# A change to a kernel

A Trainium2 kernel in raw Bass. Each change is traced through the code before it is run; then its result is given, and at the end why.

## The inputs

From the reference program:

~~~python
D_MODEL = 1024
BATCH = 1
SEQ = 1024
DEPTH = 1
DEC_BATCH = 8
DEC_SEQ = 1
PAST_LEN = 8192
PAGE_SIZE = 128
N_MEM = 256
D_MIX = D_MODEL
D_CONV = D_MIX // 2
D_GLA = D_MIX - D_CONV
CONV_W = 31
GLA_HEADS = 4
GLA_DK = D_GLA // 2 // GLA_HEADS
GLA_DV = D_GLA // GLA_HEADS
GLA_RANK = 16
GLA_TAU = 16.0
GLA_CHUNK = 16
XA_HEADS = 4
XA_HD = D_MODEL // XA_HEADS
D_FF = 4 * D_MODEL
EPS = 1e-6
D_IN = 2 * D_CONV + 2 * GLA_HEADS * GLA_DK + GLA_HEADS * GLA_DV + D_GLA + GLA_RANK
kernel_name = 'hybrid_conformer_gla_xattn_decoder_step'
_drawn_inputs = setup_inputs
def setup_inputs(seed: int = 0) -> dict:
    key = jax.random.key(seed)
    ks = jax.random.split(key, 32)
    f32 = jnp.float32
    def nrm(k, shape, scale):
        return scale * jax.random.normal(k, shape, f32)
    return {
        'x_prompt': nrm(ks[0], (BATCH, SEQ, D_MODEL), 1.0),
        'x_sample': nrm(ks[1], (DEC_BATCH, DEC_SEQ, D_MODEL), 1.0),
        'cache_conv': nrm(ks[2], (DEPTH, DEC_BATCH, CONV_W - 1, D_CONV), 0.5),
        'state_gla': nrm(ks[3], (DEPTH, DEC_BATCH, GLA_HEADS, GLA_DK, GLA_DV), 1.0),
        'cache_mem_k': nrm(ks[4], (DEPTH, DEC_BATCH, N_MEM, XA_HEADS, XA_HD), 1.0),
        'cache_mem_v': nrm(ks[5], (DEPTH, DEC_BATCH, N_MEM, XA_HEADS, XA_HD), 1.0),
        'mem_prompt': nrm(ks[6], (BATCH, N_MEM, D_MODEL), 1.0),
        'norm_mix_g': 1.0 + nrm(ks[7], (DEPTH, D_MODEL), 0.02),
        'w_in': nrm(ks[8], (DEPTH, D_MODEL, D_IN), D_MODEL ** -0.5),
        'w_alpha': nrm(ks[9], (DEPTH, GLA_RANK, GLA_HEADS * GLA_DK), GLA_RANK ** -0.5),
        'b_alpha': nrm(ks[10], (DEPTH, GLA_HEADS * GLA_DK), 0.1),
        'w_dw': nrm(ks[11], (DEPTH, CONV_W, D_CONV), CONV_W ** -0.5),
        'b_dw': nrm(ks[12], (DEPTH, D_CONV), 0.02),
        'conv_ln_g': 1.0 + nrm(ks[13], (DEPTH, D_CONV), 0.02),
        'conv_ln_b': nrm(ks[14], (DEPTH, D_CONV), 0.02),
        'gla_norm_g': 1.0 + nrm(ks[15], (DEPTH, GLA_DV), 0.02),
        'w_out': nrm(ks[16], (DEPTH, D_MIX, D_MODEL), D_MIX ** -0.5),
        'norm_xa_g': 1.0 + nrm(ks[17], (DEPTH, D_MODEL), 0.02),
        'mem_norm_g': 1.0 + nrm(ks[18], (DEPTH, D_MODEL), 0.02),
        'w_xq': nrm(ks[19], (DEPTH, D_MODEL, D_MODEL), D_MODEL ** -0.5),
        'w_xk': nrm(ks[20], (DEPTH, D_MODEL, D_MODEL), D_MODEL ** -0.5),
        'w_xv': nrm(ks[21], (DEPTH, D_MODEL, D_MODEL), D_MODEL ** -0.5),
        'w_xo': nrm(ks[22], (DEPTH, D_MODEL, D_MODEL), D_MODEL ** -0.5),
        'norm_ffn_g': 1.0 + nrm(ks[23], (DEPTH, D_MODEL), 0.02),
        'w_up': nrm(ks[24], (DEPTH, D_MODEL, D_FF), D_MODEL ** -0.5),
        'w_down': nrm(ks[25], (DEPTH, D_FF, D_MODEL), D_FF ** -0.5),
        'final_g': 1.0 + nrm(ks[26], (D_MODEL,), 0.02),
    }
def setup_inputs(seed=0):
    import zlib
    import numpy as np
    out = dict(_drawn_inputs(seed))
    spreads = {}
    factors = {'b_dw': 3.599,
     'conv_ln_g': 5.849,
     'conv_ln_b': 7.665,
     'gla_norm_g': 6.857,
     'norm_xa_g': 8.0,
     'mem_norm_g': 2.897,
     'norm_ffn_g': 3.363,
     'final_g': 2.745}
    for name, (base, spread) in spreads.items():
        noise = np.random.default_rng([zlib.crc32(name.encode()), seed]).standard_normal(out[name].shape)
        drawn = base * np.exp(spread * noise) if base else spread * noise
        out[name] = __import__('jax').numpy.asarray(drawn.astype(out[name].dtype))
    for name, factor in factors.items():
        out[name] = (out[name] * factor).astype(out[name].dtype)
    return out
~~~

## The kernel

This version passes the check below. Parts that the changes do not touch are left out, as marked.

~~~python
from contextlib import ExitStack
import concourse.bass as bass
from concourse import mybir
F32 = mybir.dt.float32
F32R = mybir.dt.float32r
I8 = mybir.dt.int8
ALU = mybir.AluOpType
ACT = mybir.ActivationFunctionType
AX = mybir.AxisListType.X
P = 128
D = 1024
KT = D // P
SEQ = 1024
NS = 8
T = NS + SEQ
NB = 3
CB = T // NB
MEM = 256
EPS = 1e-6
DC = 512
CT = DC // P
CW = 31
H = 4
# ... lines 24 to 27 left out
C = 128
NC_ = SEQ // C
# ... lines 30 to 45 left out
assert len(ORDER) == T_OUT
N_UNITS = 2 * (len(LEVELS) + 1)
UNIT_PLACE = [(I_V + u // 2, 1 + u % 2) for u in range(N_UNITS - 2)] + [(I_R + 3, 0), (I_R + 3, 1)]
LAST_BLOCK = NB - 1
END_BLOCKS = [(0, NS + 3 * P), (NS + 3 * P, 3 * P), (NS + 6 * P, 2 * P)]
END_GROUPS = [None, [NS + P * i for i in (3, 4, 5)], [NS + P * i for i in (6, 7)]]
END_ROOT = [None, 0, 3]
SLOTS = {}
for _g in range(4):
    SLOTS.setdefault((PLACE["kv", 9 + 2 * _g] + (1, 1, 2, 1)[_g], LAST_BLOCK), []).append(("mv", _g))
for _j in range(2 * NB):
    SLOTS.setdefault((T_IN + I_C, 1), []).append(("z", _j))
for _m in range(4):
    for _g in range(3):
        SLOTS.setdefault((PLACE["in", I_V + _m + 1], _g), []).append(("v", _m, _g))
for _u, (_i, _b) in enumerate(UNIT_PLACE):
# ... lines 62 to 69 stand in the diff
for _h in range(H):
    UNITS += [("s", _h, _p) for _p in range(4)]
    if _h < 2:
        UNITS.append(("k", _h, 0))
UNITS += [("k", 2, 0), ("k", 3, 0)]
UNIT_AT = {u: n for n, u in enumerate(UNITS)}
EXPS = [0]
for _u in UNITS:
    EXPS.append(EXPS[-1] + (2 if _u[0] == "s" else 1))
TAPS = [(m, w) for m in range(CT) for w in range(CW) if m < CT - 1 or w >= POOL_TAPS]
G_MEM, G_MIX, G_XA, G_FF, G_FIN = 0, 8, 16, 24, 32
P_BDW, P_LNG, P_LNB, P_GLAG, P_BAL = 40, 44, 48, 52, 53
P_WDW = 55
NPAR = P_WDW + CT * CW
def build(nc, a, o):
    names = ExitStack()
    with names:
        base = (nc.sbuf_base + 31) // 32 * 32
        def at(name, offset, shape, dt=F32):
            return nc.alloc_sbuf_tensor_at(name, shape, dt, offset=base + offset)
        def sem(name):
            return names.enter_context(nc.semaphore(name))
# ... lines 92 to 110 left out
        ones = at("ones", o1 + 512, [P, P])
# ... lines 112 to 132 left out
        o_sm = o_r + H * T * 4
# ... lines 134 to 140 left out
        r_t = at("r_t", o_u, [P, H, CW - 1 + SEQ])
# ... lines 142 to 146 left out
        w_more = at("w_more", o_u, [P, 2, KT, P])
        x_in = at("x_in", o_y, [P, KT, T])
        m_op = at("m_op", o_v, [P, KT, 2, MEM], F32R)
        m_raw = at("m_raw", o_r, [P, KT, MEM])
        mvt = at("mvt", o_r + 2 * T * 4, [P, 2, 2, MEM])
        m_out = at("m_out", o_r + 3 * T * 4, [P, 2, 2, MEM])
        msq = at("msq", o_z, [P, KT, MEM])
        tap_terms = at("tap_terms", o_v, [P, 3, SEQ])
        acc_split = at("acc_split", o_tmp, [P, 2, T], F32R)
        ones_high = at("ones_high", o2 - MEM * 4, [P, P], F32R)
        smp_prod = rstd[:, 0:NS * CW]
        v_feat = [conv_in[:, 0, 0:T], conv_in[:, 1, 0:T]]
        ln_sum = rstd[:, :]
        ln_sq = [tmp[:, 0, :], conv_in[:, 3, 0:T], tmp[:, 0, :]]
        sc_t = at("sc_t", o_r, [P, 2, NC_, 2, C])
# ... lines 162 to 168 stand in the diff
        o_strip = walpha_mask
        o_sample = small[:, 160:192]
        sample_norm = small[:, 80:112]
        vb = [acc[:, 0:NS * DV], at("vb1", o_cs, [P, NS * DV])]
        ox = o1 + SPLIT
        k_op = at("k_op", ox, [P, 2, 2, 2, MEM], F32R)
        v_op = at("v_op", ox + 8192, [P, 2, 2, 2, MEM], F32R)
        ex = at("ex", ox + 16384, [P, NC_, MEM])
        ex_smp = at("ex_smp", ox + 24576, [P, H, MEM])
        qzs = at("qzs", ox + 28672, [P, 2, 2, NS, 33])
        assert 28672 + 2 * 2 * NS * 33 * 4 <= KT * T * 4
        cache_a = [at(f"cache_a{i}", (4 + 2 * i) * 2 * T * 4, [P, NS, 2 * MEM]) for i in range(2)]
        cache_b = [at(f"cache_b{i}", o1 + 16384 * i, [P, NS, 2 * MEM]) for i in range(4)]
        key_slot = lambda h: cache_a[h] if h < 2 else cache_b[h - 2]
        value_slot = lambda h: (h + 2) % 4
        o_smp = at("o_smp", o_acc, [P, D])
        pz = at("pz", o_tmp, [P, 2, 2, NS, 33])
        PS = [names.enter_context(nc.psum_tensor(f"ps{i}", [P, NB, 512], F32)) for i in range(2)]
# ... lines 187 to 207 left out
        conv_low = sem("conv_low")
# ... lines 209 to 213 left out
        ones_ready = sem("ones_ready")
# ... lines 215 to 252 left out
        conv_normed = sem("conv_normed")
        conv_silu = sem("conv_silu")
        scores_zeroed = sem("scores_zeroed")
        chunk_kv = sem("chunk_kv")
        decays_ready = sem("decays_ready")
        state_ready = sem("state_ready")
        gla_out = sem("gla_out")
        sample_kq_ready = sem("sample_kq_ready")
        q_strip_zeroed = sem("q_strip_zeroed")
        q_strip_ready = sem("q_strip_ready")
        v_spilled = sem("v_spilled")
        v_broadcast = sem("v_broadcast")
        sample_kv = sem("sample_kv")
        sample_state = sem("sample_state")
        sample_out_read = sem("sample_out_read")
        sample_squared = sem("sample_squared")
# ... lines 269 to 274 stand in the diff
        x_reloaded = [sem("x_reloaded0"), sem("x_reloaded1"), sem("x_reloaded2")]
        x_spilled = sem("x_spilled")
        q_block_done = sem("q_block_done")
        q_evicted = sem("q_evicted")
        q_high = sem("q_high")
        q_low = sem("q_low")
        k_raw_loaded = sem("k_raw_loaded")
        v_raw_loaded = sem("v_raw_loaded")
        k_high_done = sem("k_high_done")
        k_low_done = sem("k_low_done")
        v_high_done = sem("v_high_done")
        v_low_done = sem("v_low_done")
        scores_ready = sem("scores_ready")
        max_ready = sem("max_ready")
        exp_ready = sem("exp_ready")
        probs_ready = sem("probs_ready")
# ... lines 291 to 322 left out
        NR = NC_ // 2
        def round_cols(t3, r, par_):
            return t3[:, :, NS + 2 * C * r:NS + 2 * C * (r + 1)].rearrange("p (a b) n -> p a b n", b=2)[:, :, par_, :]
        def by_head(v):
            return v.rearrange("p (h s) -> p h s", h=H)
# ... lines 328 to 339 left out
        def wait_read(eng, name):
            _, b, n = misc(name)
            eng.wait_ge(misc_free[b], n + 1)
# ... lines 343 to 370 left out
        go_bank = [[PS[1][:, 0, :], PS[1][:, 1, :]], [PS[1][:, 2, :], PS[0][:, 2, :]]]
# ... lines 372 to 376 left out
        def _(sp):
            sp.dma_start(par[:, :], a["par"]).then_inc(params_loaded, 16)
            def load_w(t, slot, wait=True):
# ... lines 380 to 385 left out
                dst = raw(t) if isinstance(t, int) else w_raw[:, slot, :, :]
                sp.dma_start(dst, src).then_inc(w_loaded[t % 4 if early else slot], 16)
# ... lines 388 to 403 left out
            for t in range(4, T_XO + 3):
# ... lines 405 to 426 left out
                if t == T_OUT + 2:
                    sp.wait_ge(v_spilled, 16)
                    wait_full(sp, ("unit", N_UNITS - 1, 1))
                    for pair in range(2):
                        for par_ in range(2):
                            h = 2 * pair + par_
                            sp.dma_start(vb[pair][DK * par_:DK * (par_ + 1), :].rearrange("p (s v) -> p s v", s=NS),
                                         v_spill[:, h * DV:(h + 1) * DV].unsqueeze(0).broadcast_to([DK, NS, DV])
                                         ).then_inc(v_broadcast, 16)
                    wait_full(sp, ("kt", 3))
# ... lines 437 to 439 left out
                    sp.wait_ge(gla_square, 2 * NR)
# ... lines 441 to 443 left out
                    sp.wait_ge(gla_gated, H)
# ... lines 445 to 459 left out
                for h in range(1, H):
# ... lines 461 to 497 left out
        def _(gp):
# ... lines 499 to 505 left out
            link(gp.memset(ones[:, :], 1.0))
            link(gp.affine_select(out=ident[:, :], in_=ident[:, :], compare_op=ALU.not_equal, fill=1.0,
# ... lines 508 to 510 left out
            def masks():
# ... lines 512 to 514 left out
                link(gp.affine_select(out=even, in_=even, compare_op=ALU.is_equal, fill=0.0,
                                      base=0, pattern=[[-2, C // 2], [0, 1]], channel_multiplier=1))
                for l, s in enumerate(LEVELS):
                    even, odd = even_odd(mask[:, l + 1, :], s)
                    link(gp.memset(even, 0))
                    nb = C // (2 * s)
                    link(gp.affine_select(out=odd, in_=odd, compare_op=ALU.is_ge, fill=0.0,
                                          base=0, pattern=[[-2 * s, nb], [0, s]], channel_multiplier=1))
                    link(gp.affine_select(out=odd, in_=odd, compare_op=ALU.is_ge, fill=0.0,
# ... lines 524 to 532 left out
            def tap_adds(w0, w1):
                dst = conv_y[:, CT - 1, NS:T]
                for w in range(w0, w1):
# ... lines 536 to 538 left out
                    gp.tensor_tensor(dst, dst, tap_terms[:, w % 3, :], ALU.add).then_inc(tap_added, 1)
            def decay_tree():
                gp.wait_ge(a_ready, 1)
                for s in LEVELS:
# ... lines 543 to 547 left out
                    if s < C // 2:
                        o_ = 2 * SEQ - 2 * SEQ // s
                        dst = a_products[:, o_:o_ + SEQ // s].rearrange("p (a n) -> p a n", a=2)
                    else:
                        dst = small[:, 0:16].rearrange("p (a c) -> p a c", a=2)
                    link(gp.tensor_tensor(dst, v[:, :, :, 0], v[:, :, :, 1], ALU.mult))
                gp.engine_nop().then_inc(tree_ready, 1)
            def lo(t, slot):
# ... lines 556 to 560 left out
                for k in (0, KT // 2):
                    part = slice(k, k + KT // 2)
                    src = raw(t)[:, part, :] if isinstance(t, int) else w_raw[:, slot, part, :]
                    gp.tensor_tensor(split(t, slot)[:, 1, part, :], src,
                                     split(t, slot)[:, 0, part, :].bitcast(F32), ALU.subtract).then_inc(w_low_done, 1)
# ... lines 566 to 595 left out
            for par_ in range(2):
                rows = slice(DK * par_, DK * (par_ + 1))
                link(gp.tensor_copy(q_strip[rows, :, :, 6 + par_], q_t[rows, :, 0:NS]))
                link(gp.tensor_tensor(qd_strip[rows, :, :, 6 + par_], q_t[rows, :, 0:NS],
# ... lines 600 to 606 left out
            for m in range(CT):
                gp.wait_ge(operand_high, 16 + m + 1)
                gp.tensor_tensor(a_op[:, m, 1, :], conv_y[:, m, :], a_op[:, m, 0, :].bitcast(F32), ALU.subtract).then_inc(conv_low, 1)
            wait_full(gp, ("smp", 0))
# ... lines 611 to 624 left out
        def _(act):
# ... lines 626 to 631 left out
            def w_high(t, slot, count=None):
# ... lines 633 to 644 left out
                act.activation(split(t, slot)[:, 0, :, :], src, ACT.Copy).then_inc(w_high_done, 1)
            def acc_high(need):
                act.wait_ge(squares_summed, need)
                act.activation(acc_split[:, 0, :], acc[:, :], ACT.Copy).then_inc(acc_high_done, 1)
# ... lines 649 to 661 left out
            for k in range(KT):
                if k % 4 == 0:
                    act.wait_ge(m_part[k // 4], 16)
                act.activation(m_op[:, k, 0, :], m_raw[:, k, :], ACT.Copy,
# ... lines 666 to 668 left out
            act.activation(msq[:, :, :], m_raw[:, :, :], ACT.Square).then_inc(square_done, 1)
# ... lines 670 to 674 left out
            def square(src, dst_first, j, n0):
                if j == 0:
                    act.activation(acc[:, :], src, ACT.Square).then_inc(square_done, 1)
                else:
                    if j >= 3:
                        act.wait_ge(squares_summed, n0 + j - 1)
                    act.activation(tmp[:, j % 2, :], src, ACT.Square).then_inc(square_done, 1)
            def square_x(k):
                if k % 2 == 0:
                    act.wait_ge(x_part[k // 2], 16)
                if k == 0:
                    act.activation(pcols(1), cols(x_in[:, 0, :]), ACT.Square).then_inc(square_done, 1)
# ... lines 687 to 693 left out
            def x_high(k):
# ... lines 695 to 697 left out
                act.activation(a_op[:, k, 0, :], x_in[:, k, :], ACT.Copy).then_inc(operand_high, 1)
            def read(name, src, dst, **kw):
                bank, b, _ = misc(name)
                wait_full(act, name)
                act.activation(dst, src(bank), ACT.Copy, **kw).then_inc(misc_free[b], 1)
# ... lines 703 to 739 left out
            def evict(i, b):
# ... lines 741 to 745 left out
                if 0 <= ic < 8 and ic % 2 == 0:
                    m = ic // 2
                    if b == 0:
# ... lines 749 to 751 left out
                        act.activation(conv_smp[:, m, :, CW - 1], bank[:, 0:NS], ACT.Copy).then_inc(sample_value_read, 1)
                        act.activation(conv_in[:, m, CW - 1:CW - 1 + CB - NS], bank[:, NS:CB], ACT.Copy).then_inc(signal, 1)
                    else:
                        c0 = CW - 1 - NS + b * CB
                        act.activation(conv_in[:, m, c0:c0 + CB], bank, ACT.Copy).then_inc(signal, 1)
# ... lines 757 to 761 left out
                elif i == I_A:
                    act.activation(a_lr[:, cols_], bank, ACT.Copy).then_inc(signal, 1)
                elif i < I_Q:
                    if i == I_K and b == 0:
                        act.wait_ge(operand_low, 16)
                    act.activation(k_t[:, i - I_K, cols_], bank, ACT.Copy).then_inc(signal, 1)
                elif i < I_V:
                    act.activation(q_t[:, i - I_Q, cols_], bank, ACT.Copy, scale=DK ** -0.5).then_inc(signal, 1)
                elif i < I_R:
# ... lines 771 to 776 left out
                    act.activation(v_feat[m % 2][:, cols_], bank, ACT.Copy).then_inc(signal, 1)
# ... lines 778 to 793 left out
            def v_read(m, g):
# ... lines 795 to 797 left out
                if g < 2:
                    src = PS[1][:, 2, :].rearrange("p (c n) -> p c n", c=4)
                    dst = v_tok[:, 4 * g:4 * g + 4, m * P:(m + 1) * P]
                else:
                    src = PS[1][0:NS, 2, 0:P]
                    dst = v_smp[:, m * P:(m + 1) * P]
                act.activation(dst, src, ACT.Copy).then_inc(v_read_done, 1)
            def scaled_tap(w):
# ... lines 806 to 815 left out
                act.activation(tap_terms[:, w % 3, :], src, ACT.Copy, scale=t_).then_inc(tap_scaled, 1)
            def q_copy(u):
# ... lines 818 to 826 left out
                for par_ in range(2):
                    rows = slice(DK * par_, DK * (par_ + 1))
                    dst = qz[pair][rows, :].rearrange("p (c a n s) -> p c a n s", c=NC_, a=2, s=s_)[:, :, par_, :, :]
                    src = even_odd(q_t[rows, pair, NS:T], s_)[0 if l == 0 else 1].rearrange("p (c n) s -> p c n s", c=NC_)
                    act.activation(dst, src, ACT.Copy).then_inc(q_copied, 1)
            def block_select(u):
                l, pair, s = unit(u)
                for g in range(2):
                    bank, b, _ = misc(("unit", u, g))
                    wait_full(act, ("unit", u, g))
                    dst = sc_t[:, pair, 4 * g:4 * g + 4, :, :].rearrange("p c a (n e s) -> p (c a) n e s", e=2, s=s)
                    src = bank[:, :].rearrange("p (x n s) -> p x n s", x=8, s=s)
                    for n_ in range(C // (2 * s)):
                        rows = slice(2 * s * n_, 2 * s * n_ + s)
                        ins = act.activation(dst[rows, :, n_, 1, :], src[rows, :, n_, :], ACT.Copy)
                        if n_ == C // (2 * s) - 1:
# ... lines 843 to 849 left out
            def key_read(g):
                read(("kt", g), lambda b: b[:, :].rearrange("p (c a n) -> p c a n", c=2, a=2), k_in[:, 2 * g:2 * g + 2, :, :])
            for i in range(N_IN):
                for b in range(NB):
# ... lines 854 to 871 left out
                    if (i, b) == (I_C + 1, 0):
# ... lines 873 to 875 left out
                        act.activation(small[:, 16:32].rearrange("p (a s) -> p a s", a=2), la[:, :, 0:NS],
                                       ACT.Copy).then_inc(decays_ready, 1)
# ... lines 878 to 890 left out
                    if (i, b) in ((I_R + 2, 1), (I_R + 2, 2)):
                        for m in ((0, 1, 2), (3,))[b - 1]:
                            act.wait_ge(centered, m + 1)
                            if m == 3:
                                act.wait_ge(centered_summed, 2)
                            act.activation(ln_sum if m == 0 else ln_sq[m - 1], conv_y[:, m, :], ACT.Square).then_inc(centered_square, 1)
                    if (i, b) == (I_R + 3, 1):
                        act.activation(small[:, 130:131], small[:, 128:129], ACT.Ln)
                        act.wait_ge(var_ready, 1)
                        link(act.activation(cols(ln_sum), pcols(1), ACT.Ln, bias=small[:, 128:129], scale=1.0 / DC))
                        act.activation(pcols(1), cols(ln_sum), ACT.Exp, scale=-0.5).then_inc(ln_scale_ready, 1)
            def silu(m):
                act.wait_ge(conv_normed, m + 1)
                act.activation(conv_y[:, m, :], conv_y[:, m, :], ACT.Silu, bias=par[:, P_LNB + m:P_LNB + m + 1],
                               scale=par[:, P_LNG + m:P_LNG + m + 1]).then_inc(conv_silu, 1)
            def conv_high(m):
                act.wait_ge(conv_silu, m + 1)
                act.activation(a_op[:, m, 0, :], conv_y[:, m, :], ACT.Copy).then_inc(operand_high, 1)
# ... lines 909 to 916 stand in the diff
                    wait_full(act, ("sum", r, pair))
                    act.activation(sc_t[:, pair, 2 * r:2 * r + 2, :, :], bank[:, :].rearrange("p (b c n) -> p c b n", b=2, n=C),
                                   ACT.Ln, bias=small[:, 128:129], scale=1.0 / DV).then_inc(misc_free[b], 1)
            act.activation(ones_high[:, :], ones[:, :], ACT.Copy).then_inc(ones_ready, 1)
            silu(0)
            silu(1)
            key_read(2)
            key_read(3)
            silu(2)
            silu(3)
            act.wait_ge(tile_done, T_OUT)
            square_round(0)
            for m in range(CT):
                conv_high(m)
            square_round(1)
# ... lines 932 to 947 stand in the diff
                act.activation(rows, rows, ACT.Exp, scale=-0.5).then_inc(gla_rstd, 1)
            act.wait_ge(sample_gated, 2)
            for h in range(H):
                act.wait_ge(gla_gated, h + 1)
                act.activation(a_op[:, CT + h, 0, :], r_t[:, h, 0:T], ACT.Copy).then_inc(operand_high, 1)
            act.wait_ge(gla_states_stored, 32)
            def residual_tile(t, m, gain, n_op, n_sq):
                act.wait_ge(ps_free, t + 1)
                if gain is not None:
                    act.activation(b_op[:, m, 0, :], x_res[:, m, :], ACT.Copy,
                                   scale=par[:, gain + m:gain + m + 1]).then_inc(operand_high, 1)
                square(x_res[:, m, :], None, m, n_sq)
                if t not in (T_OUT, T_XO):
                    w_high(t + 2, (t + 2) % 2)
            w_high(T_OUT + 2, T_OUT % 2)
# ... lines 963 to 966 left out
            def key_high(h):
# ... lines 968 to 972 left out
                act.activation(k_op[:, h % 2, 0, :, :], k_raw[:, :, :], ACT.Copy).then_inc(k_high_done, 1)
            def value_high(h):
# ... lines 975 to 977 left out
                act.activation(v_op[:, h % 2, 0, :, :], v_raw[:, :, :], ACT.Copy).then_inc(v_high_done, 1)
            def q_top(n, b):
# ... lines 980 to 983 left out
                act.activation(a_op[:, n, 0, c_], tmp[:, n % 2, c_], ACT.Copy).then_inc(q_high, 1)
            def exps(n):
# ... lines 986 to 990 left out
                for i in range(2 if kind == "s" else 1):
                    dst = ex[:, 2 * p + i, :] if kind == "s" else ex_smp[:, h, :]
                    act.activation(dst, M[n % 2][:, i * MEM:(i + 1) * MEM], ACT.Exp, bias=small[:, 32 + col + i:33 + col + i],
# ... lines 994 to 997 left out
            def pt_round(h, u):
# ... lines 999 to 1002 left out
                act.activation(pt_cols(h, 0), PS[1][:, 0:2, :], ACT.Copy).then_inc(pt_high, 1)
            def attn_round(h, u):
                for d in range(2):
                    act.wait_ge(attn_out, 4 * h + (d + 1 if u == 0 else 4))
                    act.activation(a_op[:, 2 * h + d, 0, NS + 512 * u:NS + 512 * (u + 1)], PS[1][:, d, :],
                                   ACT.Copy).then_inc(attn_high, 1)
# ... lines 1009 to 1050 left out
            act.wait_ge(sample_attn_turned, H)
            act.activation(a_op[:, :, 0, 0:NS], M[1][:, 64:128].rearrange("p (k s) -> p k s", s=NS),
                           ACT.Copy).then_inc(sample_attn_high, 1)
# ... lines 1054 to 1058 left out
            def up(t, j, m, count):
                act.wait_ge(ps_free, t + 1)
                act.activation(tmp[:, j, :], tmp[:, j, :], ACT.Square).then_inc(scalar_step, 1)
                act.wait_ge(scalar_step, n_up0 + count + 1)
                dst = a_op[:, bass.ds(m, 1), 0, :].rearrange("p a n -> p (a n)")
                act.activation(dst, tmp[:, j, :], ACT.Copy).then_inc(hidden_high, 1)
# ... lines 1065 to 1082 left out
            def final_gain(x, m):
                return act.activation(x, x, ACT.Copy, scale=par[:, G_FIN + m:G_FIN + m + 1])
# ... lines 1085 to 1094 left out
            for b, (c0, w) in enumerate(END_BLOCKS):
                for j, m in enumerate((KT - 2, KT - 1)):
# ... lines 1097 to 1099 left out
                    act.activation(tmp[:, j, c0:c0 + w], x_res[:, m, c0:c0 + w], ACT.Square).then_inc(end_square, 1)
# ... lines 1101 to 1112 left out
        def _(pe):
# ... lines 1114 to 1132 left out
            def sums(need, n_sums, width=None):
                pe.wait_ge(squares_summed, need)
                for j, (c0, w) in enumerate(ALL if width is None else [(0, width)]):
                    if j >= 2:
                        pe.wait_ge(sums_read, n_sums + j - 1)
                    pe.matmul(M[j % 2][:, 0:w], ones[:, :], acc[:, c0:c0 + w], start=True, stop=True).then_inc(sums_ready, 1)
            def split_sums(n, n_sums, blocks=range(NB)):
                pe.wait_ge(ones_ready, 1)
                pe.wait_ge(acc_low_done, n)
                for j in blocks:
# ... lines 1143 to 1145 left out
                    pe.matmul(M[j % 2][:, 0:w], ones_high[:, :], acc_split[:, 0, c0:c0 + w], start=True, stop=False)
                    pe.matmul(M[j % 2][:, 0:w], ones_high[:, :], acc_split[:, 1, c0:c0 + w], start=False, stop=True).then_inc(sums_ready, 1)
            def fill(name, ops):
                bank, b, n = misc(name)
                if n >= 1:
                    pe.wait_ge(misc_free[b], n)
                ops(bank).then_inc(misc_full[b], 1)
            def mv_turn(g):
                def ops(bank):
                    for j in range(2):
                        for mt in range(2):
                            last = pe.transpose(bank[:, (2 * mt + j) * P:(2 * mt + j + 1) * P],
                                                mvt[:, g % 2, j, mt * P:(mt + 1) * P], ident[:, :])
                    return last
                pe.wait_ge(ps_free, PLACE["kv", 9 + 2 * g] + 1)
                fill(("mv", g), ops)
            def z_product(j):
                pair, b = divmod(j, NB)
                fill(("z", j), lambda bank: pe.matmul(bank[:, 0:CB], walpha[:, pair * P:(pair + 1) * P],
                                                      a_lr[:, b * CB:(b + 1) * CB], start=True, stop=True))
            def v_turn(m, g):
# ... lines 1167 to 1171 left out
                else:
                    for j in range(4):
                        c = 4 * g + j
                        last = pe.transpose(bank[:, j * P:(j + 1) * P], src[:, NS + C * c:NS + C * (c + 1)], ident[:, :])
                last.then_inc(v_turned, 1)
            def channel_sum(signal):
                for b in range(NB):
                    last = pe.matmul(PS[1][:, b, 0:CB], ones[:, :], ln_sum[:, b * CB:(b + 1) * CB], start=True, stop=True)
                last.then_inc(signal, 1)
            def unit_scores(u, g):
                l, pair, s = unit(u)
                def ops(bank):
                    for j in range(4):
                        c = 4 * g + j
                        last = pe.matmul(bank[:, j * C:(j + 1) * C], k_t[:, pair, NS + C * c:NS + C * (c + 1)],
                                         qz[pair][:, C * c:C * (c + 1)], start=True, stop=True)
                    return last
# ... lines 1189 to 1194 left out
                fill(("unit", u, g), ops)
            def key_turn(g):
                def ops(bank):
                    for j in range(4):
                        c, pair = 2 * g + j // 2, j % 2
                        last = pe.transpose(bank[:, j * P:(j + 1) * P], k_t[:, pair, NS + C * c:NS + C * (c + 1)], ident[:, :])
                    return last
                fill(("kt", g), ops)
# ... lines 1203 to 1230 left out
            def x_sums():
                pe.wait_ge(squares_summed, 1 + KT)
                for b in range(NB):
                    pe.matmul(PS[1][:, b, 0:CB], ones[:, :], acc[:, b * CB:(b + 1) * CB], start=True, stop=True).then_inc(sums_ready, 1)
# ... lines 1235 to 1291 left out
            def chunk_sum(c):
                if c % 2 == 0:
                    wait_read(pe, ("kt", c // 2))
                if c >= 2:
                    pe.wait_ge(state_ready, 2 * (c - 1))
                for h in range(H):
# ... lines 1298 to 1301 left out
            def outputs(r):
                if r == 1:
                    pe.wait_ge(ps_free, T_OUT)
                if r >= 2:
                    pe.wait_ge(gla_square, 2 * (r - 1))
                parts = [(j, 2 * r + j % 2, j // 2, par_) for j in range(4) for par_ in range(2)]
                for j, c, pair, par_ in parts:
                    h = 2 * pair + par_
                    last = pe.matmul(go_bank[r % 2][par_][:, j * C:(j + 1) * C], v_tok[:, c, h * DV:(h + 1) * DV],
                                     sc_t[:, pair, c, par_, :], start=(j == 0), stop=False)
                pe.wait_ge(state_ready, 2 * (2 * r + 1))
                for j, c, pair, par_ in parts:
                    if c >= 1:
                        p0 = DK * par_
                        last = pe.matmul(go_bank[r % 2][par_][:, j * C:(j + 1) * C], state[p0:p0 + DK, c - 1, pair, :],
                                         q_t[p0:p0 + DK, pair, NS + C * c:NS + C * (c + 1)], start=False, stop=(j == 3))
# ... lines 1318 to 1327 stand in the diff
                    for pair in range(2):
                        for g in range(2):
                            for j in range(4):
                                s, w0 = 4 * g + j, 6 - 2 * (2 * pair + g)
                                last = pe.matmul(bank[32 * j:32 * j + 32, 0:DV], strip[:, pair, s, w0:w0 + 32],
                                                 values(pair)[:, s * DV:(s + 1) * DV], start=(first and pair == 0 and g == 0),
                                                 stop=(not first and pair == 1 and g == 1))
                return last
            pe.wait_ge(block_read, 2 * N_IN)
            chunk_sum(0)
            chunk_sum(1)
            key_turn(2)
            key_turn(3)
            for g in range(2):
                wait_read(pe, ("unit", N_UNITS - 1, g))
            pe.wait_ge(q_updated, 16)
            pe.wait_ge(conv_normed, CT)
            outputs(0)
# ... lines 1346 to 1366 stand in the diff
                pe.wait_ge(gla_low, k - CT + 1)
            t = T_OUT
# ... lines 1369 to 1374 stand in the diff
            tile_product(t + 1, (t + 1) % 2, a_op, ALL, wait_conv, range(0, CT))
            for t, ks in ((T_OUT, range(CT, CT + 1)), (T_OUT + 1, range(CT, CT + 1)),
                          (T_OUT, range(CT + 1, KT)), (T_OUT + 1, range(CT + 1, KT))):
                tile_product(t, t % 2, a_op, ALL, wait_gla, ks)
            for m in range(2, KT):
                t = T_OUT + m
                tile_product(t, t % 2, a_op, ALL, no_wait)
            sel = ident[:, :].rearrange("p (j r) -> p r j", r=32)[:, 0:2, :]
            def scores(n):
                kind, h, p = UNITS[n]
                bank = M[n % 2]
                if n == 0:
                    pe.wait_ge(sums_read, 7)
                if n >= 2:
                    pe.wait_ge(exp_ready, EXPS[n - 1])
                if kind == "s":
# ... lines 1391 to 1393 left out
                    for i in range(2):
                        c0 = NS + C * (2 * p + i)
                        for k in range(2):
                            for j, (qp, kp) in enumerate(((0, 0), (0, 1), (1, 0))):
                                last = pe.matmul(bank[:, i * MEM:(i + 1) * MEM], a_op[:, 2 * h + k, qp, c0:c0 + C],
# ... lines 1399 to 1416 left out
            def turn(h, u):
# ... lines 1418 to 1424 left out
                for mt in range(2):
                    for j in range(4):
                        last = pe.transpose(PS[1][:, mt, j * C:(j + 1) * C], ex[:, 4 * u + j, mt * P:(mt + 1) * P], ident[:, :])
# ... lines 1428 to 1459 left out
            def sample_back(h):
                pe.wait_ge(sample_attn_read, h + 1)
                pe.wait_ge(sample_probs_placed, H)
# ... lines 1463 to 1603 left out
            def end_sum_wide():
                c0, w = END_BLOCKS[0]
                pe.wait_ge(squares_summed, 25 + KT - 2 + 2)
                pe.matmul(M[0][:, 0:w], ones[:, :], acc[:, c0:c0 + w], start=True, stop=True).then_inc(sums_ready, 1)
# ... lines 1608 to 1622 left out
            for j, c0 in enumerate(END_GROUPS[1]):
                last = pe.matmul(M[1][:, j:j + 1], acc[:, c0:c0 + P], ones[:, 0:1], start=(j == 0), stop=(j == 2))
# ... lines 1625 to 1631 left out
            for j, c0 in enumerate(END_GROUPS[2]):
                pe.matmul(M[0][:, j:j + 1], acc[:, c0:c0 + P], ones[:, 0:1], start=(j == 0), stop=False)
            pe.wait_ge(end_square, 6)
            for j, c0 in enumerate(END_GROUPS[2]):
                last = pe.matmul(M[0][:, j:j + 1], tmp[:, 1, c0:c0 + P], ones[:, 0:1], start=False, stop=(j == 1))
# ... lines 1637 to 1639 left out
        def _(dve):
# ... lines 1641 to 1647 left out
            def low(dst, src, gain, hi, sem_, need):
                dve.wait_ge(sem_, need)
                if gain is None:
                    return dve.tensor_tensor(dst, src, hi.bitcast(F32), ALU.subtract)
                return dve.scalar_tensor_tensor(out=dst, in0=src, scalar=gain, in1=hi.bitcast(F32),
                                                op0=ALU.mult, op1=ALU.subtract)
            def first_low(k0):
                part = slice(k0, k0 + KT // 2)
                dve.tensor_tensor(w_split[:, 0, 1, part, :], w_raw[:, 0, part, :], w_split[:, 0, 0, part, :].bitcast(F32),
                                  ALU.subtract).then_inc(w_low_done, 1)
# ... lines 1658 to 1666 left out
            def kv_evac(g):
# ... lines 1668 to 1670 left out
                if g < 4:
                    dst = m_out[:, g % 2, :, :]
                    if g >= 2:
                        dve.wait_ge(mem_kv_stored[g % 2], 16)
                else:
                    dst = mvt[:, g % 2, :, :]
                    if g >= 6:
                        wait_full(dve, ("mv", g - 6))
                dve.tensor_tensor(dst, kv_pair(g), m_rstd[:, :].unsqueeze(1).broadcast_to([P, 2, MEM]), ALU.mult).then_inc(ps_free, 2)
            def add_square(k):
# ... lines 1681 to 1687 left out
                dst = pcols(1) if k < KT - 1 else cols(acc[:, :])
                dve.tensor_tensor(dst, pcols(1), cols(tmp[:, k % 2, :]), ALU.add).then_inc(squares_summed, 1)
# ... lines 1690 to 1774 left out
            def level_select(u, g):
# ... lines 1776 to 1781 left out
                if u == N_UNITS - 1:
                    dst = sc_t[0:s, pair, 4 * g:4 * g + 4, :, :].rearrange("p c a (e s) -> p (c a) e s", e=2)[:, :, 1, :]
                    src = bank[0:s, :].rearrange("p (x s) -> p x s", x=8)
                    dve.tensor_copy(dst, src).then_inc(misc_free[b], 1)
                    return
                dst = sc_t[:, pair, 4 * g:4 * g + 4, :, :].rearrange("p c a (n e s) -> p (c a) n e s", e=2, s=s_)
                e = 0 if l == 0 else 1
                mk = even_odd(mask[:, l, :], s_)[e].unsqueeze(1).broadcast_to([P, 8, C // (2 * s_), s_])
                dve.copy_predicated(dst[:, :, :, e, :], mk, bank[:, :].rearrange("p (x n s) -> p x n s", x=8, s=s_)).then_inc(misc_free[b], 1)
# ... lines 1791 to 1799 left out
            dve.scalar_tensor_tensor(out=la[:, :, :], in0=la[:, :, :], scalar=0.0, in1=lnz[:, :, :],
                                     op0=ALU.min, op1=ALU.subtract).then_inc(log_a_ready, 1)
# ... lines 1802 to 1839 left out
                            dve.wait_ge(decays_ready, 1)
                            dve.wait_ge(q_updated, 16)
                        dve.tensor_copy(state[:, 0, pair, :], kvp).then_inc(state_ready, 1)
                    else:
                        if pair == 0:
                            dve.wait_ge(state_ready, 2 * c)
                        dve.scalar_tensor_tensor(out=state[:, c, pair, :], in0=state[:, c - 1, pair, :],
                                                 scalar=small[:, pair * NC_ + c:pair * NC_ + c + 1], in1=kvp,
                                                 op0=ALU.mult, op1=ALU.add).then_inc(state_ready, 1)
            def gate_round(r):
                if r == 0:
                    for h in range(H):
                        wait_in_tile(dve, I_R + h)
                dve.wait_ge(gla_out, r + 1)
                for par_ in range(2):
# ... lines 1855 to 1860 stand in the diff
            state_after(2)
            state_after(3)
# ... lines 1863 to 1874 stand in the diff
            for pair in range(2):
                src = bank[:, 0:P].rearrange("p (j x a g b) -> p a g j x b", j=4, a=2, g=2, b=2, x=4)[:, pair, :, :, 0, :]
                dst = o_sample[:, 16 * pair:16 * pair + 16].rearrange("p (b g j) -> p g j b", b=2, g=2)
# ... lines 1878 to 1883 stand in the diff
            dve.wait_ge(sample_gated, 1)
            dve.wait_ge(sample_rstd, 1)
            dve.tensor_tensor(r4, r4, by_head(sample_norm), ALU.mult).then_inc(sample_gated, 1)
            def gate(h):
                dve.wait_ge(gla_rstd, h + 1)
                dve.wait_ge(gla_products, 2 * NR)
                r3 = r_t[:, h, NS:T].rearrange("p (c n) -> p c n", n=C)
                dve.tensor_tensor(r3, r3, sc_t[:, h // 2, :, h % 2, :], ALU.mult).then_inc(gla_gated, 1)
            def gla_rest(h):
                low(a_op[:, CT + h, 1, :], r_t[:, h, 0:T], None, a_op[:, CT + h, 0, :], operand_high, 21 + h).then_inc(gla_low, 1)
            gate(0)
            gate(1)
            gla_rest(0)
            gate(2)
            gla_rest(1)
# ... lines 1899 to 1901 left out
            def acc_low(n):
                dve.wait_ge(acc_high_done, n)
                dve.tensor_tensor(acc_split[:, 1, :], acc[:, :], acc_split[:, 0, :].bitcast(F32), ALU.subtract).then_inc(acc_low_done, 1)
# ... lines 1905 to 1920 left out
            def key_low(h):
                dve.wait_ge(k_high_done, h + 1)
                dve.tensor_tensor(k_op[:, h % 2, 1, :, :], k_raw[:, :, :], k_op[:, h % 2, 0, :, :].bitcast(F32),
                                  ALU.subtract).then_inc(k_low_done, 1)
            def value_low(h):
                dve.wait_ge(v_high_done, h + 1)
                dve.tensor_tensor(v_op[:, h % 2, 1, :, :], v_raw[:, :, :], v_op[:, h % 2, 0, :, :].bitcast(F32),
                                  ALU.subtract).then_inc(v_low_done, 1)
# ... lines 1929 to 1951 left out
            def pt_rest(h, u):
                dve.wait_ge(pt_high, 2 * h + u + 1)
                dve.tensor_tensor(pt_cols(h, 1), PS[1][:, 0:2, :], pt_cols(h, 0).bitcast(F32), ALU.subtract).then_inc(pt_low, 1)
            def attn_rest(h, u):
                for d in range(2):
                    dve.wait_ge(attn_high, 4 * h + 2 * u + d + 1)
                    c0 = NS + 512 * u
                    dve.tensor_tensor(a_op[:, 2 * h + d, 1, c0:c0 + 512], PS[1][:, d, :],
                                      a_op[:, 2 * h + d, 0, c0:c0 + 512].bitcast(F32), ALU.subtract).then_inc(attn_low, 1)
# ... lines 1961 to 2055 left out
            dve.tensor_tensor(a_op[:, :, 1, 0:NS], M[1][:, 64:128].rearrange("p (k s) -> p k s", s=NS),
                              a_op[:, :, 0, 0:NS].bitcast(F32), ALU.subtract).then_inc(sample_attn_low, 1)
# ... lines 2058 to 2061 left out
            def up(t, j, m, count):
# ... lines 2063 to 2067 left out
                dst = a_op[:, bass.ds(m, 1), 1, :].rearrange("p a n -> p (a n)")
                dve.tensor_tensor(dst, tmp[:, j, :], hi, ALU.subtract).then_inc(hidden_low, 1)
# ... lines 2070 to 2135 left out
def kernel(x_prompt, x_sample, cache_conv, state_gla, cache_mem_k, cache_mem_v, mem_prompt, norm_mix_g, w_in,
# ... lines 2137 to 2188 left out
    return (y[NS:].reshape(1, SEQ, D), y[:NS].reshape(NS, 1, D),
            r["conv_p"].transpose(2, 1, 0).reshape(1, 1, CW - 1, DC),
            r["conv_s"].transpose(2, 3, 1, 0).reshape(1, NS, CW - 1, DC),
            r["gla_p"].reshape(2, DK, 2, DV).transpose(2, 0, 1, 3).reshape(1, 1, H, DK, DV),
            r["gla_s"].reshape(2, DK, 2, NS, DV).transpose(3, 2, 0, 1, 4).reshape(1, NS, H, DK, DV),
            r["mk"].transpose(2, 1, 0).reshape(1, 1, MEM, H, HD),
            r["mv"].transpose(1, 0, 2).reshape(1, 1, MEM, H, HD))
~~~

## The check

Each version is built for the chip and then run in the instruction-level simulator with its race detector on. The run must end, and the outputs must be finite and agree with the reference within bounds. A version can fail by a data race, a semaphore race, a deadlock, NaN or inf, wrong values, a read of memory that it has not written, or a refusal by the build. The simulator fills memory that was never written with NaN and refuses most reads of bytes that still belong to an earlier tile. The race detector takes semaphore waits and drains, with what follows from them, as order. Queue order serves between TensorE's matmuls and transposes, except in the row-tile case below; on another engine it does not order a compute instruction's write after an earlier compute instruction's read, whatever the distance. It also counts as data races, when nothing orders them, two engines on one PSUM bank and 32-partition quadrant, reads included; two matmuls from different row tiles of one tiling mode into one bank and quadrant; and two Pool instructions in which different Q7 cores both read or both write the same 16 partitions, the cores being counted from each operand's start partition. A wait on an engine's compute instruction covers its earlier compute instructions. Most reads of SBUF or PSUM bytes last written under another tensor's name are refused, padding included.

## Change 1, to the kernel above

~~~diff
--- before.py
+++ after.py
@@ -62,8 +62,8 @@
     SLOTS.setdefault((PLACE["in", _i], _b), []).extend(("unit", _u, g) for g in range(2))
 MISC = {name: n for n, name in enumerate(
     [name for p in range(T_OUT) for b in range(NB) for name in SLOTS.get((p, b), ()) if name[0] != "v"]
-    + [("kt", g) for g in range(4)] + [("sum", r, pair) for r in range(2) for pair in range(2)] + [("smp", 0)]
-    + [("sum", 2, pair) for pair in range(2)] + [("smp_turn", 0)] + [("sum", 3, pair) for pair in range(2)] + [("smp_sum", 0)])}
+    + [("kt", g) for g in range(4)] + [("smp", 0)] + [("sum", 0, pair) for pair in range(2)] + [("smp_turn", 0)]
+    + [("sum", r, pair) for r in (1, 3, 2) for pair in range(2)] + [("smp_sum", 0)])}
 SLOTS.setdefault((PLACE["in", I_R + 2], 1), []).append(("mean",))
 SLOTS.setdefault((PLACE["in", I_R + 3], 1), []).insert(0, ("var",))
 UNITS = []
@@ -162,7 +162,10 @@
         qz = [acc[:, 0:SEQ], at("qz1", o_cs, [P, SEQ])]
         k_in = at("k_in", o_tmp, [P, NC_, 2, P])
         state = at("state", o_z, [P, NC_, 2, DV])
-        sq_t = at("sq_t", (KT - 2) * 2 * T * 4, [P, H, T])
+        sq_low = at("sq_low", (KT - 2) * 2 * T * 4, [P, 2, H, 2 * C], F32R)
+        sq_high = at("sq_high", (KT - 2) * 2 * T * 4 + 2 * H * 2 * C * 4, [P, 2, H, 2 * C], F32R)
+        sq_raw = at("sq_raw", (KT - 2) * 2 * T * 4, [P, 2, H, 2 * C])
+        sq_last = at("sq_last", (2 * (KT - 3) + 1) * T * 4, [P, H, 2 * C])
         st_smp = at("st_smp", o_k, [P, 2, SEQ])
         q_strip = rstd[:, 0:2 * NS * 38].rearrange("p (a s w) -> p a s w", a=2, s=NS)
         qd_strip = at("qd_strip", CT * 2 * T * 4, [P, 2, NS, 38])
@@ -269,6 +272,8 @@
         sample_rstd = sem("sample_rstd")
         sample_gated = sem("sample_gated")
         gla_square = sem("gla_square")
+        square_high = sem("square_high")
+        square_split = sem("square_split")
         gla_rstd = sem("gla_rstd")
         gla_products = sem("gla_products")
         gla_gated = sem("gla_gated")
@@ -909,8 +914,13 @@
             def square_round(r):
                 for par_ in range(2):
                     act.wait_ge(gla_products, 2 * r + par_ + 1)
-                    act.activation(round_cols(sq_t, r, par_), go_bank[r % 2][par_].rearrange("p (a n) -> p a n", a=2),
-                                   ACT.Square).then_inc(gla_square, 1)
+                    dst = sq_last[:, par_:H:2, :] if r == NR - 1 else sq_raw[:, r % 2, par_:H:2, :]
+                    act.activation(dst, go_bank[r % 2][par_].rearrange("p (a n) -> p a n", a=2), ACT.Square).then_inc(gla_square, 1)
+                if r == NR - 1:
+                    return
+                for par_ in range(2):
+                    act.wait_ge(gla_square, 2 * r + par_ + 1)
+                    act.activation(sq_high[:, r % 2, par_:H:2, :], sq_raw[:, r % 2, par_:H:2, :], ACT.Copy).then_inc(square_high, 1)
             def log_round(r):
                 for pair in range(2):
                     bank, b, _ = misc(("sum", r, pair))
@@ -932,16 +942,17 @@
             log_round(0)
             square_round(2)
             log_round(1)
-            log_round(2)
             square_round(3)
             act.wait_ge(sample_out_read, 1)
             act.activation(sample_norm, o_sample, ACT.Square).then_inc(sample_squared, 1)
             log_round(3)
+            log_round(2)
             bank, b, _ = misc(("smp_sum", 0))
             wait_full(act, ("smp_sum", 0))
             link(act.activation(sample_norm, bank[:, 0:H * NS], ACT.Ln, bias=small[:, 128:129], scale=1.0 / DV))
             act.activation(sample_norm, sample_norm, ACT.Exp, scale=-0.5).then_inc(sample_rstd, 1)
             for pair in range(2):
+                wait_read(act, ("sum", 2, pair))
                 wait_read(act, ("sum", 3, pair))
             for h in range(H):
                 rows = sc_t[:, h // 2, :, h % 2, :]
@@ -1318,10 +1329,18 @@
                 last.then_inc(gla_out, 1)
             def sums_of(r):
                 for pair in range(2):
-                    pe.wait_ge(gla_square, 2 * (r + 1))
-                    fill(("sum", r, pair), lambda bank: pe.matmul(bank[:, :].rearrange("p (b n) -> p b n", b=2), ones[:, :],
-                                                                  sq_t[:, 2 * pair:2 * pair + 2, NS + 2 * C * r:NS + 2 * C * (r + 1)],
-                                                                  start=True, stop=True))
+                    def ops(bank):
+                        dst = bank[:, :].rearrange("p (b n) -> p b n", b=2)
+                        if r == NR - 1:
+                            return pe.matmul(dst, ones[:, :], sq_last[:, 2 * pair:2 * pair + 2, :], start=True, stop=True)
+                        pe.matmul(dst, ones_high[:, :], sq_high[:, r % 2, 2 * pair:2 * pair + 2, :], start=True, stop=False)
+                        return pe.matmul(dst, ones_high[:, :], sq_low[:, r % 2, 2 * pair:2 * pair + 2, :], start=False, stop=True)
+                    if r == NR - 1:
+                        pe.wait_ge(gla_square, 2 * NR)
+                    else:
+                        pe.wait_ge(ones_ready, 1)
+                        pe.wait_ge(square_split, r + 1)
+                    fill(("sum", r, pair), ops)
             def sample_out(bank):
                 for strip, values in ((qd_strip, lambda pair: st_smp[:, pair, :]), (q_strip, lambda pair: vb[pair])):
                     first = strip is qd_strip
@@ -1346,21 +1365,20 @@
             chunk_sum(2)
             chunk_sum(3)
             outputs(1)
-            sums_of(0)
             chunk_sum(4)
             chunk_sum(5)
             outputs(2)
-            sums_of(1)
             chunk_sum(6)
             chunk_sum(7)
             pe.wait_ge(gla_state_loaded, 16)
             pe.wait_ge(sample_kv, 2)
             pe.wait_ge(q_strip_ready, 1)
             fill(("smp", 0), sample_out)
-            sums_of(2)
+            sums_of(0)
             outputs(3)
             wait_read(pe, ("smp", 0))
             fill(("smp_turn", 0), lambda bank: pe.transpose(bank[:, 0:P], o_strip[:, :], ident[:, :]))
+            sums_of(1)
             def wait_conv(k):
                 pe.wait_ge(conv_low, k + 1)
             def wait_gla(k):
@@ -1369,6 +1387,7 @@
             tile_product(t, t % 2, a_op, ALL[:2], wait_conv, range(0, 2))
             sums_of(3)
             tile_product(t, t % 2, a_op, ALL[2:], no_wait, range(0, 2))
+            sums_of(2)
             pe.wait_ge(sample_squared, 1)
             fill(("smp_sum", 0), lambda bank: pe.matmul(bank[:, 0:H * NS], ones[:, :], sample_norm, start=True, stop=True))
             tile_product(t, t % 2, a_op, ALL, wait_conv, range(2, CT))
@@ -1855,6 +1874,10 @@
                     r4 = round_cols(r_t[:, :, 0:T], r, par_)
                     dve.scalar_tensor_tensor(out=r4, in0=go_bank[r % 2][par_].rearrange("p (a n) -> p a n", a=2),
                                              scalar=par[:, P_GLAG:P_GLAG + 1], in1=r4, op0=ALU.mult, op1=ALU.mult).then_inc(gla_products, 1)
+            def square_low(r):
+                dve.wait_ge(square_high, 2 * (r + 1))
+                dve.tensor_tensor(sq_low[:, r % 2, :, :], sq_raw[:, r % 2, :, :], sq_high[:, r % 2, :, :].bitcast(F32),
+                                  ALU.subtract).then_inc(square_split, 1)
             state_after(0)
             state_after(1)
             gate_round(0)
@@ -1863,12 +1886,14 @@
             gate_round(1)
             state_after(4)
             state_after(5)
+            square_low(0)
             gate_round(2)
             state_after(6)
             state_after(7)
             bank, b, _ = misc(("smp", 0))
             wait_full(dve, ("smp", 0))
             dve.tensor_copy(o_strip[:, :], bank[:, 0:DV]).then_inc(misc_free[b], 1)
+            square_low(1)
             gate_round(3)
             bank, b, _ = misc(("smp_turn", 0))
             wait_full(dve, ("smp_turn", 0))
@@ -1878,6 +1903,7 @@
                 link(dve.tensor_copy(dst, src))
             dve.engine_nop().then_inc(misc_free[b], 1)
             dve.engine_nop().then_inc(sample_out_read, 1)
+            square_low(2)
             r4 = r_t[:, :, 0:NS]
             dve.scalar_tensor_tensor(out=r4, in0=by_head(o_sample), scalar=par[:, P_GLAG:P_GLAG + 1], in1=r4,
                                      op0=ALU.mult, op1=ALU.mult).then_inc(sample_gated, 1)
~~~

### Trace

1. The diff, hunk by hunk.
   - MISC order becomes kt0-3, smp, sum(0,·), smp_turn, sum(1,·), sum(3,·), sum(2,·), smp_sum.
   - `sq_t` is replaced by `sq_low`, `sq_high`, `sq_raw` (on `sq_low`'s address) and `sq_last`.
   - Semaphores `square_high` and `square_split` are added.
   - `square_round` writes the new buffers and adds a rounded copy for r < 3.
   - ACT runs `log_round(3)` before `log_round(2)` and adds waits on sum 2.
   - `sums_of` uses two F32R matmuls for r < 3 and one F32 matmul for r = 3.
   - The PE fills are reordered.
   - DVE gets `square_low(0..2)`.

2. Bytes. T = 1032 and a row is T*4 = 4128 bytes. `sq_low` starts at 12*4128 = 49536 and takes 2*4*256*4 = 8192 bytes, ending at 57728. `sq_high` ends at 65920, below 16*4128 = 66048. `sq_last` starts at 11*4128 = 45408 and takes 4096 bytes, ending at 49504, below 49536. `qd_strip` covers 33024 to 35456. The new live buffers do not meet it or each other, except for the intended `sq_raw`/`sq_low` alias. All offsets divide by 32. `sq_last` lies in row `a_op[:,5,1,:]`, and the others lie in rows 6 and 7.

3. Is `a_op` still being read when the squares start? ACT has `act.wait_ge(tile_done, T_OUT)` before `square_round(0)`, so the input tiles are finished. The products then running on PE use k = 0..3 only. Closed.

4. Shapes. `go_bank[..][par_]` holds column block j with pair = j // 2 and chunk 2r + j % 2, so "(a n)" gives [P, 2 pairs, 256]. `par_:H:2` selects heads {0,2} or {1,3}, which is 2*pair + par_. The sum reads heads `2*pair:2*pair+2`, [P,2,256], into 512 fp32 columns, one bank. Its output order (head, chunk, n) is the order `log_round` unpacks. Values keep their places.

5. Names and aliasing. For r = 0, ACT writes all four heads of `sq_raw[:,0]`; the copies wait for `gla_square` 1 and 2 and write `sq_high[:,0]`. DVE waits for `square_high` 2, so both reads of `sq_raw` by ACT are done, then reads `sq_raw` and writes `sq_low` on the same elements. PE reads `sq_low` and `sq_high` under the names last written. The operands match the existing `acc_split` pattern: F32R output, and `bitcast(F32)` on the high part. The matmul pairs F32R with F32R, and `ones_high` is behind `ones_ready`. For r = 3 it pairs `ones` with `sq_last`, both F32, fully written by two squares. No foreign-name read here.

6. Is slot 0 rewritten too soon? `square_round(2)` writes `sq_raw[:,0]`, the bytes PE reads as `sq_low[:,0]`. ACT runs `log_round(0)` first, and its `wait_full` on sum(0,0) and sum(0,1) covers both matmuls; these waited for `square_split` 1, so DVE's write is covered too. Slot 1 is used only by round 1. Round 3 uses `sq_last` and needs no slot. Closed.

7. Counts on the misc banks. The printed uses (n per bank, `misc_free[b]` ≥ n) are consistent with alternating banks; the body of `misc` is left out. Call kt0's bank X. X receives kt0, kt2, smp, sum01, sum10, sum30, sum20, smp_sum. Y receives kt1, kt3, sum00, turn, sum11, sum31, sum21. PE issues kt2, kt3, smp, sum0, turn, sum1, sum3, sum2, smp_sum, exactly the list order. Each fill waits for its predecessor's release, so increments from ACT and DVE on one `misc_free` cannot swap.

8. Can the new order deadlock?
   - smp needs kt2's release from `key_read(2)`, which is early on ACT.
   - sum00 needs kt3's release and `square_split` 1. `square_low(0)` follows `state_after(5)` and needs `square_round(0)`, which needs `gla_products` 2 from `gate_round(0)`. All precede.
   - sum01 needs DVE's smp copy, which comes after `state_after(7)`; PE issued `chunk_sum(7)` and `outputs(2)` beforehand. `gate_round(2)` needs only `gla_out` 3.
   - `outputs(3)` needs `gla_square` 4 and `state_ready` 14. `square_round(1)` stands before `log_round(0)` on ACT, and `state_after(6)` is already passed.
   - DVE's `square_low(1)` needs `square_high` 4, issued before `log_round(0)`.
   - turn needs sum00's release by `log_round(0)`.
   - sum10 needs sum01's release. sum11 needs turn's release, which DVE gives after `gate_round(3)`; that needs `gla_out` 4, and `outputs(3)` is behind PE.
   - ACT: `square_round(2)` needs `gla_products` 6, then `log_round(1)`, then `square_round(3)` needs 8. None waits on a later PE fill.
   - DVE's `sample_out_read` comes before `square_low(2)`; that waits for `square_high` 6, given before ACT's `log_round(1)`.
   - PE's sum(3) needs `gla_square` 8, and sum(2) needs `square_split` 3 and the release by `log_round(3)`. ACT's order 3 then 2 agrees with PE's. smp_sum needs sum20's release, given by `log_round(2)`.
   
   No cycle among the printed lines.

9. Waits lost with the moved `sums_of` calls. `outputs(2)` and `outputs(3)` guard their banks with their own `gla_square` 2 and 4, and every square follows the products, so both readers are finished. `chunk_sum` has `state_ready`. The third bank of T_OUT, `PS[0][:,2,:]` if T_OUT is even, is written after `sums_of(3)`, which still waits for `gla_square` 8. Closed. SP's `gla_square` total stays 8, since the new copies count on `square_high`; its following lines are left out, but 8 still implies `outputs(3)` finished.

10. `sc_t` overwrites. `log_round(r)` writes chunks 2r and 2r+1, last read by `outputs(r)`, which PE issued before the corresponding sum. The Exp on whole rows needs every log write: `wait_read(act, ("sum", 2, pair))` now covers the last log round and, with it, the earlier ones. Sum 3's wait alone does not cover round 2; the added line does.

11. Overwriting the square buffers with GLA operands. `a_op[:,5,1]` is written by `gla_rest(1)` after `operand_high` 22, issued by ACT after `log_round(3)` had waited for the `sq_last` matmuls. `a_op[:,6..7]` follow `log_round(2)`, which waited for sum 2. Ordered.

12. The M banks after this phase. smp_sum is still last on X, and Y now ends with sum21 instead of sum31. ACT reads it in `log_round(2)`, and its later `acc_high` leads to `acc_low_done`, on which the next sums wait. Numerically, high plus low keeps almost the whole fp32 value, and the 0/1 stationary operand is exact.

13. Weighing. No certain fault appears. The riskiest new access is round 2's overwrite of slot 0 while PE may read round 0's parts, closed by `wait_full(act, ("sum", r, pair))` in `log_round(0)`. Remaining doubt rests on left-out lines, such as another user of row `a_op[:,5,1,:]`. The forecast is a pass.

Verdict before the run: it passes the check (chance of passing: 84 in 100).

### Result

The version failed with a data race.

~~~text
PsumBankConflict: PSUM bank conflict (core 0): PE WRITE(ps1) and the earlier Activation READ(ps1) both use PSUM bank 3, partitions 0-31, and nothing orders them: the earlier instruction is Activation instruction #248 and engine PE is only synchronized with Activation instructions through #247.
Prior Instruction I-1251 : ACT Activation wait:S[gla_products]>=5 out=[dt.float32@sq_raw_97_set:[[2048, 128], [512, 2], [1, 256]]] in=[dt.float32@ps1_set:[[1536, 128], [1, 512]], 0, 1, 0] func=ActivationFunctionType.Square  update:S[gla_square]++1
Current Instruction I-4414 :  PE Matmult wait:S[conv_low]>=1 out=[dt.float32@ps1_set:[[1536, 128], [1, 344]]] in=[dt.float32r@a_op_49_set:[[16512, 128], [1, 344]], dt.float32r@w_split_50_set+2048:[[4096, 128], [1, 128]]] start_tensor_calc=True stop_tensor_calc=False tile_size=(128, 128) tile_position=(0, 0) 
~~~

## Trying a fix

The current instruction is PE's Matmult with wait conv_low>=1, writing `ps1` bank 3 from slot 1 of the weights: the first block of T_OUT, so T_OUT is odd. The prior one is ACT #248, a Square that waited for gla_products>=5, so round 2 with par_ 0, reading `go_bank[0][0]`, which is `PS[1][:, 0, :]`. PE is synchronized through #247 only. Before the change, `sums_of(2)` stood before `outputs(3)` and waited for gla_square 6. Its move behind `tile_product(t, t % 2, a_op, ALL[:2], wait_conv, range(0, 2))` leaves only the wait for 4 in `outputs(3)`. Bank `PS[1][:, 1, :]`, read by the sixth square, has the same gap. PE has to wait for six squares before this product; the sums can keep their new order. `PS[1][:, 2, :]` and `PS[0][:, 2, :]` follow gla_square 8 in `sums_of(3)`.

~~~diff
--- before.py
+++ after.py
@@ -1385,4 +1385,5 @@
                 pe.wait_ge(gla_low, k - CT + 1)
             t = T_OUT
+            pe.wait_ge(gla_square, 2 * (NR - 1))
             tile_product(t, t % 2, a_op, ALL[:2], wait_conv, range(0, 2))
             sums_of(3)
~~~

The wait for 6 covers both round 2 squares, and through gla_products 6 also DVE's reads of the two banks. ACT reaches them after `log_round(0)`, whose sums PE has already issued, and `gate_round(2)` needs no later PE work, so no cycle arises. Increments 7 and 8 follow the six that are counted. The remaining risk is a second fault on left-out lines, such as another user of the bytes of `sq_last`. Chance of passing: 88 in 100.

The patched version passed the check.

The pass confirms that the wait for 6 closes the race and that the check finds no second fault behind it; the patched version was not run on a chip. The patch cures the fault and keeps the new order of the sums. Both blocks of the product now wait for six squares, although bank 0 needs only the fifth. No other printed place needs mending.

## Why change 1 failed

The deciding rule is the check's: two engines on one PSUM bank and quadrant must be ordered, reads included. Before the change, `sums_of(2)` protected these banks, since its wait for `gla_square` 2*(2+1) = 6 stood on PE ahead of the first T_OUT product. `sums_of(1)` does not replace it: it waits for `square_split` 2, and its fills reach ACT no further than `log_round(0)`, just before `square_round(2)`.

A chip could be harmed if the two accesses meet: the PSUM page of the Trainium skill says that a TensorE write meeting a ScalarE read in one bank and quadrant raises `PSUM_COLLISION`, and that the colliding reader mostly gets wrong data. A late square would also read the product instead of the GLA output; not run.

The trace in hindsight. Step 9 went wrong. It closed the removed waits with "`outputs(2)` and `outputs(3)` guard their banks with their own `gla_square` 2 and 4", which concerns rounds 0 and 1. For the product it examined only the third bank, supposed to be "`PS[0][:,2,:]` if T_OUT is even", and credited `sums_of(3)`. That call stands after the `ALL[:2]` product, so banks 0 and 1 were never tested. With T_OUT odd the third bank is `PS[1][:,2,:]`, `go_bank[1][0]`, which the wait for 8 does cover.

The printed code gave the question without that parity: `go_bank[0]` lies in `PS[1]`, and PE's highest wait on `gla_square` before the product had fallen from 6 to 4. Step 6 even placed `square_round(2)` after `log_round(0)`, but asked only about the square buffers, and step 8 asked only about cycles. The buffer arithmetic and bank order of steps 2 and 7 recount correctly.

To carry over. When a block is moved later on its engine, list each wait inside it with its value. For every buffer or PSUM bank touched between the old and new place, check that the remaining waits, with the order that follows from them, cover the earlier conflicting accesses of the other engines. In one PSUM bank and quadrant, any access of another engine conflicts, reads included.
